# Two gated mixing layers, then feed-forward, pooling and differential attention stages

A Trainium2 kernel in Tile, and a series of changes to it. Each change is traced through the code, then its result is given.

`first_layer` runs once for each of two layers: the tensor engine accumulates split-float32 projections in PSUM, and the scalar, vector and GPSIMD engines normalise, exponentiate and gate the results. The PSUM tags are `mm` with three banks, `mb` with three and `gl` with two, and every `bank` tile fills one bank. `gla`, `moba_pair` and `mem_pair` are generators whose stages are interleaved with the projections by `next` calls. SBUF tiles share slots by tag in the pools `p1` and `t1`; a tile takes its slot at its first write, after every reader of an earlier holder is done, and tiles of one tag are first written in code order. Weight chunks stream in through `take` and `prefetch`, and the second block then runs the feed-forward, pooling and attention stages.

## The inputs

The reference program's inputs, by name, type and shape:

~~~text
x: float32 [1, 256, 1024]
mem: float32 [1, 256, 1024]
g_pre: float32 [2, 1024]
w_in: float32 [2, 1024, 3344]
g_q_moba: float32 [2, 64]
g_k_moba: float32 [2, 64]
w_gate_up: float32 [2, 16, 128]
b_gate_up: float32 [2, 128]
g_gla_out: float32 [2, 64]
g_mem: float32 [2, 1024]
w_mem_kv: float32 [2, 1024, 512]
g_q_mem: float32 [2, 64]
g_k_mem: float32 [2, 64]
w_out: float32 [2, 1024, 1024]
meta_tokens_2: float32 [16, 1024]
ffn_norm_pre_2: float32 [2, 2, 1024]
ffn_norm_post_2: float32 [2, 2, 1024]
ffn_w1_2: float32 [2, 2, 1024, 2816]
ffn_w3_2: float32 [2, 2, 1024, 2816]
ffn_w2_2: float32 [2, 2, 2816, 1024]
mix_norm_pre_2: float32 [2, 1024]
mix_norm_post_2: float32 [2, 1024]
pool_w_2: float32 [1, 4, 256, 256]
pool_b_2: float32 [1, 4, 256]
pool_scale_2: float32 [1, 1024]
attn_w_qkv_2: float32 [1, 1024, 3072]
attn_w_o_2: float32 [1, 1024, 1024]
attn_lambda_q1_2: float32 [1, 64]
attn_lambda_k1_2: float32 [1, 64]
attn_lambda_q2_2: float32 [1, 64]
attn_lambda_k2_2: float32 [1, 64]
attn_subln_2: float32 [1, 128]
~~~

## The kernel

This version passes the check below. Parts that the changes do not touch are left out, as marked.

~~~python
import math
from contextlib import ExitStack, contextmanager, nullcontext
import numpy as np
import concourse.bass as bass
import concourse.tile as tile
from concourse import mybir
F32 = mybir.dt.float32
F32R = mybir.dt.float32r
U32 = mybir.dt.uint32
AF = mybir.ActivationFunctionType
OP = mybir.AluOpType
AX = mybir.AxisListType
PSUM = bass.MemoryType.PSUM
D = 1024
S = 256
KD = 8
NMETA = 16
L2 = NMETA + S
FF = 2816
KF = FF // 128
EPS = 1e-6
CH = 8
WB = 6
RB = 4
ST = 1024
BIG = 1e30
LAMBDA_INIT = 0.8 - 0.6 * math.exp(-0.3)
C_QA, C_KA, C_VA, C_GA, C_QB, C_KB, C_VB, C_GB, C_RB, C_QM, C_GM = (
    0, 512, 1024, 1536, 2048, 2176, 2304, 2560, 2816, 2832, 3088)
def block(name, idx, k, c, w=128):
    return [(name, idx, 128 * k, c + 128 * n) for n in range(w // 128)]
def plan_in(l):
    p = []
    for k in range(0, KD, 2):
        for j in (k, k + 1):
            p += block("w_in", (l,), j, C_VB, 256)
            p += block("w_in", (l,), j, C_QM, 256)
        for j in (k, k + 1):
            p += block("w_in", (l,), j, C_QB)
            p += block("w_in", (l,), j, C_KB)
    return p
def plan_cols(name, idx, cols, nk):
    p = []
    for c in cols:
        for k in range(nk):
            p += block(name, idx, k, c)
    return p
def plan_kouter(name, idx, cols, ks):
    p = []
    for k in ks:
        for c in cols:
            p += block(name, idx, k, c)
    return p
WOUT_ORDER = ((4, 5, 0, 1, 2, 3, 6, 7), (4, 5, 6, 7, 0, 1, 2, 3))
GLA_HEAD = 0
BP = ()
STATS_K = 4
DEFER = 12
AFTER_K = 3
GP_MUL = ()
GP_BD = ()
GATES = (((4, 5), (0, 1), (2, 3), (6, 7)), ((4, 5), (6, 7), (0, 1), (2, 3)))
WOUT_GROUPS = ((0, 1, 2), (3, 4, 5), (6, 7))
WO_GROUPS = ((0, 1, 2), (3, 4, 5, 6), (7,))
def plan_mem(l):
    p = []
    for k in range(KD):
        p += block("w_mem_kv", (l,), k, 0, 512)
    return p
# ... lines 70 to 84 left out
NG = 3
def plan_ffn(i, j):
    p = []
    for k in range(KD):
        for m in range(NG):
            p += block("ffn_w1_2", (i, j), k, 128 * m)
            p += block("ffn_w3_2", (i, j), k, 128 * m)
    for m in range(NG, KF):
        p += plan_cols("ffn_w1_2", (i, j), (128 * m,), KD)
        p += plan_cols("ffn_w3_2", (i, j), (128 * m,), KD)
    p += plan_cols("ffn_w2_2", (i, j), [128 * m for m in range(KD)], KF)
    return p
def plan_pool():
    p = []
    for g in range(4):
        for k in range(2):
            p += block("pool_w_2", (0, g), k, 0, 256)
    return p
def plan_attn():
    p = plan_kouter("attn_w_qkv_2", (0,), [2048 + 128 * m for m in range(6)], range(KD))
    p += plan_cols("attn_w_qkv_2", (0,), [2048 + 128 * m for m in (6, 7)], KD)
    for m in range(8):
        p += plan_cols("attn_w_qkv_2", (0,), (128 * m, 1024 + 128 * m), KD)
    for g in WO_GROUPS:
        p += plan_kouter("attn_w_o_2", (0,), [128 * m for m in g], range(KD))
    return p
def full_plan():
    p, bounds = plan_first(0) + plan_first(1), []
    for q in (plan_ffn(0, 0), plan_pool(), plan_ffn(0, 1), plan_ffn(1, 0), plan_attn(), plan_ffn(1, 1)):
        p += q
        bounds.append(len(p))
    return p, bounds
def vec_names():
    v = []
    for l in range(2):
        v += [("g_pre", (l,), 8), ("g_mem", (l,), 8), ("ffn_norm_pre_2", (l, 0), 8), ("ffn_norm_pre_2", (l, 1), 8),
              ("ffn_norm_post_2", (l, 0), 8), ("ffn_norm_post_2", (l, 1), 8), ("mix_norm_pre_2", (l,), 8),
              ("mix_norm_post_2", (l,), 8), ("g_q_moba", (l,), 1), ("g_k_moba", (l,), 1), ("g_q_mem", (l,), 1),
              ("g_k_mem", (l,), 1), ("b_gate_up", (l,), 1), ("g_gla_out", (l,), 1)]
    v += [("pool_b_2", (0,), 8), ("pool_scale_2", (0,), 8), ("attn_subln_2", (0,), 1)]
    v += [(f"attn_lambda_{n}_2", (0,), 1) for n in ("q1", "k1", "q2", "k2")]
    return v
VEC = {}
NVEC = 0
# ... lines 129 to 131 left out
class Kern:
    def __init__(self, tc, ctx, io):
# ... lines 134 to 136 left out
        P = lambda **k: ctx.enter_context(tc.tile_pool(**k))
# ... lines 138 to 150 left out
        self.vec = self.const.tile([128, NVEC + 512], F32, name="vec")
        nc.sync.dma_start(self.vec, io["vecs"])
        self.h = [self.res.tile([128, L2], F32, name=f"h{k}") for k in range(KD)]
        self.xh = [self.res.tile([128, L2], F32R, name=f"xh{k}") for k in range(KD)]
        self.xl = [self.res.tile([128, L2], F32R, name=f"xl{k}") for k in range(KD)]
# ... lines 156 to 162 left out
    def nm(self, s):
        self.uid += 1
        return f"{s}_{self.uid}"
    def gv(self, name, idx, k=0, w=1):
        o = VEC[name, idx] + k
        return self.vec[:, o:o + w]
    def table(self, name):
        self.tc.keep_in_program_order(self.nc.scalar.preload_act_table_set(name))
    def load_chunk(self, n, pieces=1):
        nc = self.nc
        raw = self.wraw.tile([128, CH * 128], F32, name=self.nm("raw"), tag="raw")
# ... lines 174 to 176 left out
        hi = self.whi.tile([128, CH * 128], F32R, name=self.nm("hi"), tag="hi")
        lo = self.wlo.tile([128, CH * 128], F32R, name=self.nm("lo"), tag="lo")
# ... lines 179 to 184 left out
    def prefetch(self, n, after=()):
        while self.loaded < min(self.nchunk, n + WB):
            with ExitStack() as ctx:
                for i in after:
                    ctx.enter_context(self.tc.issue_after(i.ins))
                self.load_chunk(self.loaded)
            self.loaded += 1
    def take(self, n, name):
        while self.plan[self.pos] is None:
            self.pos += 1
        assert self.plan[self.pos][0] == name, (self.plan[self.pos], name)
        c, o = divmod(self.pos, CH)
        assert o + n <= CH
        if o == 0 or c not in self.chunks:
            if c in self.chunks and any(0 < b - self.pos <= DEFER for b in self.bounds):
                self.deferred = c
            else:
                self.prefetch(c)
        self.pos += n
        hi, lo = self.chunks[c]
        s = slice(128 * o, 128 * (o + n))
        return hi[:, s], lo[:, s]
    def mm3(self, out, a, b, start, stop):
        mm = self.nc.tensor.matmul
        mm(out, a[1], b[0], start=start, stop=False)
        mm(out, a[0], b[1], start=False, stop=False)
        mm(out, a[0], b[0], start=False, stop=stop)
    def mm3s(self, outs, ws, x, start, stop):
        mm = self.nc.tensor.matmul
        for out, w in zip(outs, ws):
            mm(out, w[1], x[0], start=start, stop=False)
            mm(out, w[0], x[0], start=False, stop=False)
        for out, w in zip(outs, ws):
            mm(out, w[0], x[1], start=False, stop=stop)
    @contextmanager
    def psum(self, **tags):
        with self.tc.tile_pool(name=self.nm("psum"), bufs=1, space=PSUM, reuse_waits="tile") as p:
            for t, n in tags.items():
                self.banks[t] = p, n
            yield
        for t in tags:
            del self.banks[t]
    def bank(self, tag="mm"):
        p, n = self.banks[tag]
        return p.tile([128, 512], F32, name=self.nm(tag), tag=tag, bufs=n)
    def consts(self):
        nc, c = self.nc, self.const
        t = lambda n, s, dt=F32: c.tile(s, dt, name=n)
# ... lines 233 to 251 left out
    def consts_first(self, c):
        nc = self.nc
        t = lambda n, s, dt=F32: c.tile(s, dt, name=n)
# ... lines 255 to 276 left out
        d0 = self.t1.tile([128, 512], F32, name="d0", tag="lg", bufs=4)[:, 0:256]
# ... lines 278 to 282 left out
    def rsqrt(self, out, src, eps, n, tmp):
        self.nc.scalar.activation(tmp, src, AF.Ln, bias=eps, scale=1.0)
        self.nc.scalar.activation(out, tmp, AF.Exp, bias=0.0, scale=-0.5)
    def split(self, hi, lo, x):
        self.nc.scalar.copy(hi, x)
        self.nc.vector.tensor_sub(lo, x, hi.bitcast(F32))
    def split_scaled(self, hi, lo, x, g):
        a = self.nc.scalar.activation(hi, x, AF.Copy, scale=g)
        return a, self.nc.vector.scalar_tensor_tensor(lo, x, g, hi.bitcast(F32), op0=OP.mult, op1=OP.subtract)
    def sumsq(self, src, pool, n, tag, eng, qtag="sq"):
        nc = self.nc
        acc = pool.tile([128, n], F32, name=self.nm("acc"), tag=tag, bufs=1)
        for k, x in enumerate(src):
            if k == 0:
                nc.scalar.activation(acc, x, AF.Square)
            else:
                q = pool.tile([128, n], F32, name=self.nm("sq"), tag=qtag, bufs=2)
                nc.scalar.activation(q, x, AF.Square)
                eng.tensor_add(acc, acc, q)
        return acc
    def first_block(self):
        tc, nc = self.tc, self.nc
        with ExitStack() as ctx:
            P = lambda **k: ctx.enter_context(tc.tile_pool(**k))
# ... lines 307 to 309 left out
            self.consts_first(self.c1)
            ctx.enter_context(self.psum(mm=3, mb=3, gl=2))
            for l in range(2):
                self.first_layer(l)
                if l == 0:
                    self.load_meta()
    def mem_prep(self, l):
        nc, p1, t1 = self.nc, self.p1, self.t1
        self.mh, self.ml = [], []
        if l == 0:
            t = p1.tile([128, KD, S], F32, name="memt", tag="ga")
            mt = [t[:, k, :] for k in range(KD)]
            nc.sync.dma_start(t, self.io["memt"].rearrange("k p n -> p k n"))
        else:
            mt = []
            for i, (p, tag) in enumerate(((p1, "att"), (t1, "X"))):
                t = p.tile([128, 4, S], F32, name=self.nm("memt"), tag=tag, bufs=1)
                mt += [t[:, k, :] for k in range(4)]
                nc.sync.dma_start(t, self.io["memt"][4 * i:4 * i + 4].rearrange("k p n -> p k n"))
        for k, m in enumerate(mt):
            hi = p1.tile([128, S], F32R, name=self.nm("mh"), tag=f"mh{k}")
            lo = p1.tile([128, S], F32R, name=self.nm("ml"), tag=f"ml{k}")
            self.split_scaled(hi, lo, m, self.gv("g_mem", (l,), k))
            self.mh.append(hi)
            self.ml.append(lo)
            if l == 0:
                if k == 0:
                    acc = t1.tile([128, S], F32, name="macc", tag="xacc", bufs=1)
                    nc.scalar.activation(acc, m, AF.Square)
                else:
                    q = t1.tile([128, S], F32, name=self.nm("mq"), tag="hsq")
                    nc.scalar.activation(q, m, AF.Square)
                    nc.gpsimd.tensor_add(acc, acc, q)
                self.macc = acc
    def stats(self, acc, r, rc):
        nc, t1 = self.nc, self.t1
        ps = self.bank("mb")
        if r is not None:
            nc.tensor.matmul(ps[:, :S], self.mean, acc, start=True, stop=True)
        for t in range(2):
            nc.tensor.matmul(ps[:, S + 2 * t:S + 2 * t + 2], acc[:, 128 * t:128 * t + 128], self.mean[:, 0:2],
                             start=True, stop=True)
        tmp = t1.tile([128, S + 4], F32, name=self.nm("st"), tag="st", bufs=1)
        o = 0 if r is not None else S
        nc.scalar.activation(tmp[:, o:], ps[:, o:S + 4], AF.Ln, bias=self.eps, scale=1.0)
        if r is not None:
            nc.scalar.activation(r, tmp[:, :S], AF.Exp, bias=0.0, scale=-0.5)
        nc.scalar.activation(rc[:, 0:2], tmp[:, S:].rearrange("p (t two) -> p t two", two=2)[:, :, 0], AF.Exp,
                             bias=0.0, scale=-0.5)
        nc.vector.tensor_scalar(rc[:, 2:4], rc[:, 0:2], 0.125, None, op0=OP.mult)
    def headnorm(self, dst, src, g):
        nc, t1 = self.nc, self.t1
        sq = t1.tile([128, S], F32, name=self.nm("hsq"), tag="hsq")
        nc.scalar.activation(sq, src, AF.Square)
        ps = self.bank("gl")
        nc.tensor.matmul(ps[:, :S], self.blk, sq, start=True, stop=True)
        rr = t1.tile([128, S], F32, name=self.nm("hrr"), tag="hrr")
        self.rsqrt(rr, ps[:, :S], self.eps, S, sq)
        nc.vector.scalar_tensor_tensor(dst, src, g, rr, op0=OP.mult, op1=OP.mult)
    def rows(self, name, x, w, tag="mm"):
        ps = [self.bank(tag) for _ in range(2)]
        for k in range(KD):
            wk = self.take(w, name)
            for t in range(2):
                ts = slice(128 * t, 128 * t + 128)
                self.mm3(ps[t][:, :128 * w], [p[k][:, ts] for p in x], wk, k == 0, k == KD - 1)
            if k % 2 and k < KD - 1:
                yield
        yield ps
    def row_norm(self, src, n, r, r8):
        nc, t1 = self.nc, self.t1
        w = 64 * n
        sq = t1.tile([128, 512], F32, name=self.nm("rsq"), tag="xn", bufs=3)[:, :w]
        nc.scalar.activation(sq, src, AF.Square, scale=r8)
        v, y, a = (t1.tile([128, 8], F32, name=self.nm(q), tag=q)[:, :n] for q in ("rv", "ry", "ra"))
        heads = lambda z: z.rearrange("p (h d) -> p h d", h=n)
        nc.vector.tensor_reduce(v, heads(sq), axis=AX.X, op=OP.add)
        self.rsqrt(y, v, self.eps, n, a)
        nc.vector.tensor_mul(a, y, y)
        nc.vector.scalar_tensor_tensor(a, v, EPS, a, op0=OP.add, op1=OP.mult)
        nc.vector.scalar_tensor_tensor(y, a, -3.0, y, op0=OP.add, op1=OP.mult)
        xn = t1.tile([128, 512], F32, name=self.nm("xn"), tag="xn", bufs=3)[:, :w]
        nc.vector.scalar_tensor_tensor(heads(xn), heads(src), r, y[:, :, None].to_broadcast([128, n, 64]),
                                       op0=OP.mult, op1=OP.mult)
        return xn
    def features(self, xn, n, g, name, tag, bufs=1):
        nc, out = self.nc, []
        for j in range(0, n, 2):
            pb = self.bank(tag)
            for i in range(2):
                for t in range(2):
                    o = 256 * i + 128 * t
                    nc.tensor.transpose(pb[:, o:o + 128], xn[t][:, 128 * (j + i):128 * (j + i) + 128], self.ident)
            f = self.p1.tile([128, 512], F32, name=self.nm(name), tag=f"{name}{j // 2}", bufs=bufs)
            nc.scalar.activation(f, pb, AF.Copy, scale=g)
            out += [f[:, 0:S], f[:, S:]]
        return out
    def sigmoid(self, x):
        nc = self.nc
        a = self.t1.tile([128, 2 * S], F32, name=self.nm("sl"), tag="sl", bufs=1)
        nc.scalar.activation(a, x, AF.Abs)
        nc.scalar.activation(a, a, AF.Exp, bias=0.0, scale=-1.0)
        nc.scalar.activation(a, a, AF.Ln, bias=self.one, scale=1.0)
        nc.vector.scalar_tensor_tensor(a, x, 0.0, a, op0=OP.min, op1=OP.subtract)
        nc.scalar.activation(a, a, AF.Exp)
        return a
    def dense(self, name, xh, xl, n, nk, o=0):
        ps = self.bank()
        for k in range(nk):
            w = self.take(1, name)
            self.mm3(ps[:, :n], w, (xh[k][:, o:o + n], xl[k][:, o:o + n]), k == 0, k == nk - 1)
        return ps
    def mem_kv(self, l):
        nc, p1, t1 = self.nc, self.p1, self.t1
        if l == 0:
            self.rmem = p1.tile([128, 4], F32, name="rmem")
            self.stats(self.macc, None, self.rmem)
        for ps in self.rows("w_mem_kv", (self.mh, self.ml), 4):
            if ps is None:
                yield
        mv = p1.tile([128, 2, S], F32, name=self.nm("mv"), tag="mv", bufs=2)
        xn = []
        for t in range(2):
            nc.scalar.activation(mv[:, t, :], ps[t][:, S:], AF.Copy, scale=self.rmem[:, t:t + 1])
            xn.append(self.row_norm(ps[t][:, :S], 4, self.rmem[:, t:t + 1], self.rmem[:, 2 + t:3 + t]))
        gk = p1.tile([128, 1], F32, name=self.nm("gkm"), tag="gkm", bufs=2)
        nc.vector.tensor_scalar(gk, self.gv("g_k_mem", (l,)), -0.0625, None, op0=OP.mult)
        self.memkv = self.features(xn, 2, gk, "mk", "mb", 2), mv
        yield
    def first_layer(self, l):
        nc, p1, t1 = self.nc, self.p1, self.t1
        h = [t[:, NMETA:] for t in self.h]
        xh = [t[:, NMETA:] for t in self.xh]
        xl = [t[:, NMETA:] for t in self.xl]
        for k in range(KD):
            self.split_scaled(xh[k], xl[k], h[k], self.gv("g_pre", (l,), k))
        acc = self.sumsq(h, t1, S, "xacc", nc.gpsimd if l else nc.vector, "hsq")
        r = p1.tile([128, S], F32, name=self.nm("r"), tag="r")
        rc = p1.tile([128, 4], F32, name=self.nm("rc"), tag="rc")
        gains = p1.tile([128, 3], F32, name=self.nm("gains"), tag="gains")
        for i, (g, c) in enumerate((("g_k_moba", -0.0625), ("g_q_moba", -0.5), ("g_q_mem", -0.5))):
            nc.vector.tensor_scalar(gains[:, i:i + 1], self.gv(g, (l,)), c, None, op0=OP.mult)
        wrb = [t1.tile([128, 128], F32R, name=self.nm("wrb"), tag=f"wrb{i}", bufs=1) for i in range(2)]
# ... lines 453 to 455 left out
        for k2 in range(0, KD, 2):
            if k2 == STATS_K:
                self.stats(acc, r, rc)
            for k in (k2, k2 + 1):
                self.mm3(prb[0:16, :S], [w[:, 16 * k:16 * k + 16] for w in wrb], (xh[k], xl[k]), k == 0, k == KD - 1)
                wv = self.take(4, "w_in")
                for t in range(2):
                    ts = slice(128 * t, 128 * t + 128)
                    self.mm3(pvb[t], (xh[k][:, ts], xl[k][:, ts]), wv, k == 0, k == KD - 1)
            for k in (k2, k2 + 1):
                for p in (pqb, pkb):
                    self.mm3(p[:, :S], self.take(1, "w_in"), (xh[k], xl[k]), k == 0, k == KD - 1)
        rb = t1.tile([128, S], F32, name=self.nm("rb"), tag="qkr", bufs=1)[0:16, :]
        nc.vector.tensor_mul(rb, prb[0:16, :S], r[0:16, :])
        qb = p1.tile([128, S], F32, name=self.nm("qb"), tag="qb")
        kb = p1.tile([128, S], F32, name=self.nm("kb"), tag="kb")
        nc.vector.scalar_tensor_tensor(qb, pqb[:, :S], 32.0 ** -0.5, r, op0=OP.mult, op1=OP.mult)
        nc.vector.tensor_mul(kb, pkb[:, :S], r)
        vb = p1.tile([128, 2, S], F32, name=self.nm("vb"), tag="vb")
        for t in range(2):
            nc.scalar.activation(vb[:, t, :], pvb[t][:, :S], AF.Copy, scale=rc[:, t:t + 1])
        qmr = p1.tile([128, 2, S], F32, name=self.nm("qmr"), tag="qmr")
        for t in range(2):
            nc.vector.tensor_scalar(qmr[:, t, :], pvb[t][:, S:], rc[:, t:t + 1], None, op0=OP.mult)
        gla = self.gla(l, rb, qb, kb, vb)
        for _ in range(GLA_HEAD):
            next(gla)
        def project(tag="mm", at=()):
            for i, ps in enumerate(self.rows("w_in", (xh, xl), 4, tag)):
                next(gla, None)
                if i in at:
                    mem_step()
            return ps
        def heads(ps, i, name, tag):
            xn = [self.row_norm(ps[t], 8, rc[:, t:t + 1], rc[:, 2 + t:3 + t]) for t in range(2)]
            return self.features(xn, 4, gains[:, i:i + 1], name, tag)
        def gates():
            for ms in GATES[l]:
                for m in ms:
                    ps = self.dense("w_in", xh, xl, S, KD)
                    nc.vector.tensor_mul(ga[:, m, :], ps[:, :S], r)
                    if m == ms[0]:
                        yield
                sg = self.sigmoid(ga[:, ms[0]:ms[1] + 1, :].rearrange("p m n -> p (m n)"))
                for i, m in enumerate(ms):
                    nc.gpsimd.tensor_mul(src[m], src[m], ga[:, m, :])
                    nc.vector.tensor_mul(src[m], src[m], sg[:, S * i:S * i + S])
                yield
        def mem_pairs():
            mk, mv = self.memkv
            qm = self.features([self.row_norm(qmr[:, t, :], 4, 1.0, 0.125) for t in range(2)], 2, gains[:, 2:3], "qm",
                               "mb")
            return [self.mem_pair(m, qm[m], mk[m], mv, src) for m in range(2)]
        src = [None] * 8
        mem = mem_pairs() if l else []
        steps = [(0,), (1,), (0,), (0, 1), (1,)]
        def mem_step():
            for i in steps.pop(0) if mem and steps else ():
                next(mem[i])
        ka = heads(project(at=(0, 2)), 0, "ka", "mm")
        mem_step()
        if l == 0:
            self.mem_prep(0)
        qa = heads(project("mb"), 1, "qa", "mb")
        mem_step()
        vps = project(at=(1,))
        va = p1.tile([128, 2, 512], F32, name=self.nm("va"), tag="va")
        for t in range(2):
            nc.scalar.activation(va[:, t, :], vps[t], AF.Copy, scale=rc[:, t:t + 1])
        for _ in gla:
            pass
        src[4:6] = self.gla_out
        ga = p1.tile([128, 8, S], F32, name=self.nm("ga"), tag="ga") if l else None
        def fill(gen, n=1):
            for _ in range(n):
                next(gen, None)
        moba = [self.moba_pair(m, qa[m], ka[m], va, src) for m in range(4)]
        more = gates() if l else self.mem_kv(0)
        for steps in ((0,), (1,), (0,), (2, 0, 1), (3, 1, 2), (2, 3), (3,)):
            for i in steps:
                next(moba[i], None)
            fill(more)
        if l == 0:
# ... lines 539 to 541 left out
            ga = p1.tile([128, 8, S], F32, name=self.nm("ga"), tag="ga")
# ... lines 543 to 550 left out
        if l == 0:
            self.mem_prep(1)
            for _ in self.mem_kv(1):
                pass
        ch, cl = [None] * 8, [None] * 8
        for n, m in enumerate(WOUT_ORDER[l]):
            if l or n > 3:
                ch[m] = p1.tile([128, S], F32R, name=self.nm("ch"), tag=f"mh{m}")
                cl[m] = p1.tile([128, S], F32R, name=self.nm("cl"), tag=f"ml{m}")
            else:
                if n % 2 == 0:
                    c = p1.tile([128, 2 * S], F32R, name=self.nm("ch"), tag=f"qa{n // 2}")
                ch[m] = c[:, S * (n % 2):S * (n % 2) + S]
                cl[m] = p1.tile([128, S], F32R, name=self.nm("cl"), tag=("st0", "st1", "st2", "qe")[n])
            self.split(ch[m], cl[m], src[m])
        for g in WOUT_GROUPS:
            ps = [self.bank("mm" if g[0] == 0 else "mb") for _ in g]
            for n, k in enumerate(WOUT_ORDER[l]):
                for p in ps:
                    self.mm3(p[:, :S], self.take(1, "w_out"), (ch[k], cl[k]), n == 0, n == KD - 1)
            for m, p in zip(g, ps):
                nc.vector.tensor_add(h[m], h[m], p[:, :S])
    def beside(self, out, m, other, name, tag):
        if out[other] is None:
            both = self.p1.tile([128, 2 * S], F32, name=self.nm(name), tag=tag)
            self.both = getattr(self, "both", {})
            self.both[name, other] = both[:, S:]
            out[m] = both[:, 0:S]
        else:
            out[m] = self.both[name, m]
        return out[m]
    def moba_pair(self, m, q, k, va, out):
        nc, p1, t1 = self.nc, self.p1, self.t1
        R = [slice(64 * e, 64 * e + 64) for e in range(2)]
        ps = [self.bank("mb") for _ in range(2)]
        for a, b, qs in ((0, 128, slice(0, 128)), (128, 384, slice(128, 256))):
            for e in range(2):
                nc.tensor.matmul(ps[e][:, a:b], q[R[e], qs], k[R[e], 0:b - a], start=True, stop=True)
        lgs, pts = [], []
        for e in range(2):
            lg = t1.tile([128, 512], F32, name=self.nm("lg"), tag="lg", bufs=4)
            st = t1.tile([128, 4], F32, name=self.nm("sm"), tag="sm", bufs=4)
            for t, (a, b, c) in enumerate(((0, 128, 128), (128, 384, 0))):
                nc.vector.tensor_tensor_reduce(lg[:, a:b], ps[e][:, a:b], self.alibi[:, 2 * m + e, c:256], -1.0, BIG,
                                               OP.add, OP.min, st[:, t:t + 1])
                nc.scalar.activation(lg[:, a:b], lg[:, a:b], AF.Exp, bias=st[:, t:t + 1], scale=-1.0,
                                     accum_out=st[:, 2 + t:3 + t])
            nc.vector.reciprocal(st[:, 2:4], st[:, 2:4])
            for t, (a, b) in enumerate(((0, 128), (128, 384))):
                nc.vector.tensor_scalar(lg[:, a:b], lg[:, a:b], st[:, 2 + t:3 + t], None, op0=OP.mult)
            lgs.append(lg)
        yield
        for lg in lgs:
            pt = self.bank("mb")
            for b in range(3):
                nc.tensor.transpose(pt[:, 128 * b:128 * b + 128], lg[:, 128 * b:128 * b + 128], self.ident)
            pT = t1.tile([128, 512], F32, name=self.nm("pT"), tag="pT", bufs=2)
            nc.scalar.copy(pT[:, :384], pt[:, :384])
            pts.append(pT)
        yield
        po = self.bank("gl")
        for j in range(2):
            for e in range(2):
                nc.tensor.matmul(po[R[e], 128 * j:256], va[:, j, 64 * (2 * m + e):64 * (2 * m + e) + 64],
                                 pts[e][:, 256 * j:256 + 128 * j], start=j == 0, stop=j == 1)
        o = self.beside(out, m, m ^ 1, "oa", f"ka{m // 2}")
        nc.scalar.copy(o, po[:, :S])
        yield
    def mem_pair(self, m, q, k, mv, out):
        nc, p1, t1 = self.nc, self.p1, self.t1
        R = [slice(64 * e, 64 * e + 64) for e in range(2)]
        ps = [self.bank("mb") for _ in range(2)]
        for t in range(2):
            for e in range(2):
                nc.tensor.matmul(ps[e][:, 256 * t:256 * t + 256], q[R[e], 128 * t:128 * t + 128], k[R[e], :],
                                 start=True, stop=True)
        lgs, pts = [], []
        for e in range(2):
            st = t1.tile([128, 4], F32, name=self.nm("sm"), tag="sm", bufs=4)
            nc.vector.tensor_reduce(st[:, 0:2], ps[e].rearrange("p (t n) -> p t n", t=2), axis=AX.X, op=OP.max,
                                    negate=True)
            lg = t1.tile([128, 512], F32, name=self.nm("lg"), tag="lg", bufs=4)
            for t in range(2):
                s = slice(256 * t, 256 * t + 256)
                nc.scalar.activation(lg[:, s], ps[e][:, s], AF.Exp, bias=st[:, t:t + 1], scale=1.0,
                                     accum_out=st[:, 2 + t:3 + t])
            nc.vector.reciprocal(st[:, 2:4], st[:, 2:4])
            for t in range(2):
                s = slice(256 * t, 256 * t + 256)
                nc.vector.tensor_scalar(lg[:, s], lg[:, s], st[:, 2 + t:3 + t], None, op0=OP.mult)
            lgs.append(lg)
        yield
        for lg in lgs:
            pt = self.bank("mb")
            for j in range(2):
                for t in range(2):
                    nc.tensor.transpose(pt[:, 256 * j + 128 * t:256 * j + 128 * t + 128],
                                        lg[:, 256 * t + 128 * j:256 * t + 128 * j + 128], self.ident)
            pT = t1.tile([128, 512], F32, name=self.nm("pT"), tag="pT", bufs=2)
            nc.scalar.copy(pT, pt)
            pts.append(pT)
        yield
        po = self.bank("mb")
        for j in range(2):
            for e in range(2):
                nc.tensor.matmul(po[R[e], 0:256], mv[:, j, 64 * (2 * m + e):64 * (2 * m + e) + 64],
                                 pts[e][:, 256 * j:256 * j + 256], start=j == 0, stop=j == 1)
        o = self.beside(out, 6 + m, 7 - m, "om", "qm0")
        nc.scalar.copy(o, po[:, :S])
        yield
    def gla(self, l, rb, qb, kb, vb):
        nc, p1, t1 = self.nc, self.p1, self.t1
        T1 = lambda n, sh=[128, S], tag=None: t1.tile(sh, F32, name=self.nm(n), tag=tag or n, bufs=1)
        wg = self.vec[0:16, NVEC + 128 * l:NVEC + 128 * l + 128]
        pz = self.bank("gl")
        nc.tensor.matmul(pz[:, :S], wg, rb, start=True, stop=True)
# ... lines 667 to 678 left out
        qe = p1.tile([128, S], F32, name=self.nm("qe"), tag="qe")
# ... lines 680 to 691 left out
        for c in range(3):
            rows = slice(64 * (c % 2), 64 * (c % 2) + 64)
            pu = self.bank("gl")
            nc.tensor.matmul(pu[:, :S], kT[rows, c // 2, :], vb[rows, c // 2, :], start=True, stop=True)
            s = p1.tile([128, S], F32, name=self.nm("st"), tag=f"st{c}")
            nc.vector.tensor_mul(s, pu[:, :S], self.hmask)
# ... lines 698 to 701 left out
        TS = (32, 16, 8, 4, 2, 1)
        X = T1("X", [128, 6, S])
        for n, T in enumerate(TS):
            bb = b.rearrange("p (c t) -> p c t", t=2 * T)
            nc.vector.tensor_sub(X[:, n, :].rearrange("p (c t) -> p c t", t=2 * T), bb,
# ... lines 707 to 718 left out
        att = p1.tile([128, 8, 128], F32, name=self.nm("att"), tag="att")
        for g in range(8):
            nc.scalar.activation(att[:, g, :], self.ident, AF.Copy, scale=dc[:, g:g + 1])
        def prepare(n):
            T = TS[n]
            v = X[:, n, :].rearrange("p (c u t) -> p c u t", u=2, t=T)
            for u, src in ((0, kb), (1, qb)):
                (nc.gpsimd if u in GP_MUL else nc.vector).tensor_mul(
                    v[:, :, u, :], v[:, :, u, :], src.rearrange("p (c u t) -> p c u t", u=2, t=T)[:, :, u, :])
            bd = t1.tile([128, 4, S // 2], F32, name=self.nm("bd"), tag="lg", bufs=4)
            (nc.gpsimd if n in GP_BD else nc.vector).tensor_tensor(
                bd.rearrange("p h (c t) -> p h c t", t=T),
                v[:, None, :, 1, :].to_broadcast([128, 4, S // (2 * T), T]),
                self.hm4[:, :, None, None].to_broadcast([128, 4, S // (2 * T), T]), op=OP.mult)
            return bd
        def finish(n, bd):
            T = TS[n]
            ps = self.bank("gl")
            for t in range(2):
                nc.tensor.matmul(ps[:, 256 * t:256 * t + 256], X[:, n, 128 * t:128 * t + 128],
                                 bd[:, :, 64 * t:64 * t + 64], start=True, stop=True)
            nc.vector.copy_predicated(
                att.rearrange("p g (c u t) -> p g c u t", u=2, t=T)[:, :, :, 1, :],
                self.lmask[T].bitcast(U32)[:, None, :, :].to_broadcast([128, 8, 64 // T, T]),
                ps.rearrange("p (g c t) -> p g c t", g=8, t=T))
        bd = None
        for n in range(7):
            last, bd = bd, (prepare(n) if n < 6 else None)
            if n:
                finish(n - 1, last)
            yield
        ob = []
        for p in range(2):
# ... lines 752 to 760 left out
            raw = t1.tile([128, S], F32, name=self.nm("obr"), tag="qkr", bufs=1)
            nc.vector.tensor_copy(raw, po[:, :S])
            o = p1.tile([128, S], F32, name=self.nm("ob"), tag=("qb", "kb")[p])
# ... lines 764 to 767 left out
    def load_meta(self):
        for k in range(KD):
            self.nc.sync.dma_start(self.h[k][:, :NMETA], self.io["metat"][k])
    def rsq(self, out, src, eps, tmp):
        self.nc.scalar.activation(tmp, src, AF.Ln, bias=eps, scale=1.0)
        self.nc.scalar.activation(out, tmp, AF.Exp, bias=0.0, scale=-0.5)
    def boundary(self, fg, pss, g, after, lo=0, cols=False):
        nc, t2 = self.nc, self.t2
        R = lambda t: t[:, lo:]
        W = lambda nme, b=1: t2.tile([128, L2], F32, name=self.nm(nme), tag=nme, bufs=b)
        s, tmp = W("s"), W("ms")
        self.rsq(R(s), pss[:, lo:L2], self.eps, R(tmp))
        acc = W("acc")
        for k in range(KD):
            h = self.h[k]
            with self.tc.issue_after(add.ins) if k else nullcontext():
                (nc.gpsimd if k in BP else nc.vector).tensor_mul(R(fg[k]), R(fg[k]), R(s))
            add = nc.vector.tensor_add(R(h), R(h), R(fg[k])) if k == 0 else add
            if k:
                nc.vector.tensor_add(R(h), R(h), R(fg[k]))
            ins = self.split_scaled(R(self.xh[k]), R(self.xl[k]), R(h), g(k))
            if k == AFTER_K:
                last = ins
            if k == 0:
                nc.scalar.activation(R(acc), R(h), AF.Square)
            else:
                q = W("sq", 2)
                nc.scalar.activation(R(q), R(h), AF.Square)
                nc.gpsimd.tensor_add(R(acc), R(acc), R(q))
        if self.deferred is not None:
            self.prefetch(self.deferred, last)
            self.deferred = None
        return lambda: self.token_scale(acc, after, lo, cols)
    def token_scale(self, acc, after, lo=0, cols=False):
        nc, t2 = self.nc, self.t2
        ph = self.bank("ss")
        r = t2.tile([128, L2], F32, name=self.nm("r"), tag="r")
        tmp = t2.tile([128, L2], F32, name=self.nm("rt"), tag="ms")
        if cols:
            rc = t2.tile([128, 4], F32, name=self.nm("rc"), tag="rc")
            for t, a in enumerate((16, 144)):
                nc.tensor.matmul(ph[:, 2 * t:2 * t + 2], acc[:, a:a + 128], self.mean[:, 0:2], start=True, stop=True)
            nc.tensor.matmul(ph[0:16, 4:6], acc[:, 0:16], self.mean[:, 0:2], start=True, stop=True)
            v = ph[:, 0:6].rearrange("p (t two) -> p t two", two=2)[:, :, 0]
            self.rsq(rc[:, 0:2], v[:, 0:2], self.eps, tmp[:, 0:2])
            self.rsq(rc[0:16, 2:3], v[0:16, 2:3], self.eps[0:16], tmp[0:16, 2:3])
            return rc
        nc.tensor.matmul(ph[:, lo:L2], self.mean, acc[:, lo:], start=True, stop=True)
        self.rsq(r[:, lo:], ph[:, lo:L2], self.eps, tmp[:, lo:])
        if after:
            self.table(after)
        return r
    def branch_out(self, ps, m, gpost, c, lo, st, bias=None, direct=1):
        nc, t2 = self.nc, self.t2
        W = lambda nme, b=1: t2.tile([128, L2], F32, name=self.nm(nme), tag=nme, bufs=b)
        R = lambda t: t[:, lo:]
        fg = W(f"fg{m}")
        q = W("fq", 3) if m else W("facc")
        if bias is None:
            nc.scalar.activation(R(q), ps, AF.Square)
            nc.vector.tensor_scalar(R(fg), ps, gpost, c, op0=OP.mult, op1=OP.mult)
        else:
            scale, b, sg, bg = bias
            nc.scalar.activation(R(q), ps, AF.Square, bias=b, scale=scale)
# ... lines 832 to 840 left out
        if m == KD - 1:
            parts = st["last"][:-2] + [st["acc"]] + st["last"][-2:]
            pss = st["pss"] = self.bank("ss")
            for n, x in enumerate(parts):
                nc.tensor.matmul(pss[:, lo:L2], self.mean, R(x), start=n == 0, stop=n == len(parts) - 1)
    def ffn(self, i, j, scale, lo=0):
# ... lines 847 to 849 left out
        with self.psum(mm=7), self.tc.tile_pool(name=self.nm("ffn"), bufs=1, reuse_waits="tile") as fp:
            fh = [fp.tile([128, L2], F32R, name=self.nm("fh"), tag=f"fh{m}") for m in range(KF)]
            fl = [fp.tile([128, L2], F32R, name=self.nm("fl"), tag=f"fl{m}") for m in range(KF)]
            X = [(self.xh[k][:, lo:], self.xl[k][:, lo:]) for k in range(KD)]
            def act(m, pa, pb):
                W = lambda nme: t2.tile([128, L2], F32, name=self.nm(nme), tag=nme, bufs=2)[:, lo:]
                a, b = W("a"), W("b")
                nc.vector.tensor_mul(a, pa[:, :n], r[:, lo:])
                nc.scalar.activation(a, a, AF.Silu)
                nc.vector.tensor_mul(b, pb[:, :n], r[:, lo:])
                nc.gpsimd.tensor_mul(a, a, b)
                self.split(fh[m][:, lo:], fl[m][:, lo:], a)
# ... lines 862 to 879 left out
    def pool_mixer(self, scale):
# ... lines 881 to 883 left out
        with self.psum(mm=7), self.tc.tile_pool(name="poolp", bufs=1, reuse_waits="tile") as pp:
            m1 = pp.tile([128, 4, 144], F32, name="m1")
            m0 = pp.tile([16, 4, 32], F32, name="m0")
# ... lines 887 to 900 left out
            bs = pp.tile([128, 3, 8], F32, name="bs")
# ... lines 902 to 906 left out
            zt = pp.tile([128, 3, D], F32, name="zt")
# ... lines 908 to 936 left out
    def diff_attention(self, scale):
        nc, t2 = self.nc, self.t2
        st_out = {}
        with self.psum(mm=3, at=4), self.tc.tile_pool(name="dap", bufs=1, reuse_waits="tile") as dp, \
                self.tc.tile_pool(name="dat", bufs=2, reuse_waits="tile") as dt:
            cm = dp.tile([128, L2], F32, name="cm")
# ... lines 943 to 945 left out
            lq = dp.tile([128, 2], F32, name="lq")
# ... lines 947 to 950 left out
            ones = dp.tile([128, 128], F32, name="ones")
# ... lines 952 to 954 left out
            el = dp.tile([128, 2], F32, name="el")
            nc.scalar.activation(el, pl[:, 0:2], AF.Exp)
            nlam = dp.tile([128, 1], F32, name="nlam")
            nc.vector.tensor_sub(nlam, el[:, 1:2], el[:, 0:1])
            nc.vector.tensor_scalar(nlam, nlam, -LAMBDA_INIT, None, op0=OP.add)
            gs = dp.tile([128, 1], F32, name="gs")
            nc.vector.tensor_scalar(gs, self.gv("attn_subln_2", (0,)), 1.0 - LAMBDA_INIT, None, op0=OP.mult)
            X = [(self.xh[k], self.xl[k]) for k in range(KD)]
            vt = dp.tile([128, 3, D], F32, name="vt")
            def vput(m, ps):
                v = dt.tile([128, L2], F32, name=self.nm("v"), tag="v", bufs=4)
                nc.vector.tensor_mul(v, ps[:, :L2], r)
                pt = self.bank("at")
                nc.tensor.transpose(pt[0:16, 256:384], v[:, 0:16], self.ident)
                for t in range(2):
                    nc.tensor.transpose(pt[:, 128 * t:128 * t + 128], v[:, 16 + 128 * t:144 + 128 * t], self.ident)
                c = slice(128 * m, 128 * m + 128)
                nc.scalar.copy(vt[:, 0:2, c], pt[:, 0:256].rearrange("p (t n) -> p t n", t=2))
                nc.scalar.copy(vt[0:16, 2, c], pt[0:16, 256:384])
# ... lines 974 to 984 left out
            def head(m):
                pq = self.dense("attn_w_qkv_2", self.xh, self.xl, S, KD, NMETA)
                q = dt.tile([128, S], F32, name=self.nm("q"), tag="q")
# ... lines 988 to 990 left out
                k = dt.tile([128, L2], F32, name=self.nm("k"), tag="k")
                nc.vector.tensor_mul(k, pk[:, :L2], r)
                yield
                st = dt.tile([128, 8], F32, name=self.nm("st"), tag="st")
                es = [dt.tile([128, 416], F32, name=self.nm("e"), tag=f"e{c}") for c in range(2)]
# ... lines 996 to 1022 left out
                aT = dt.tile([128, 384], F32, name=self.nm("aT"), tag="aT")
                nc.scalar.copy(aT, pt[:, :384])
                am = dt.tile([16, 256], F32, name=self.nm("am"), tag="am")
# ... lines 1026 to 1032 left out
                sq = dt.tile([128, S], F32, name=self.nm("sq"), tag="dsq")
                nc.scalar.activation(sq, po[:, :S], AF.Square)
                o = dt.tile([128, S], F32, name=self.nm("o"), tag="o")
# ... lines 1036 to 1039 left out
                rr = dt.tile([128, S], F32, name=self.nm("rr"), tag="rr")
                self.rsqrt(rr, pn[:, :S], self.eps, S, sq)
                nc.vector.tensor_mul(o, o, rr)
                hi = dp.tile([128, S], F32R, name=self.nm("oh"), tag=f"oh{m}")
                lo = dp.tile([128, S], F32R, name=self.nm("ol"), tag=f"ol{m}")
# ... lines 1045 to 1047 left out
            def wo(g):
                ps = [self.bank("at" if len(g) == 4 else "mm") for _ in g]
                for k in range(KD):
                    for p in ps:
                        self.mm3(p[:, :S], self.take(1, "attn_w_o_2"), (oh[k], ol[k]), k == 0, k == KD - 1)
                    yield
                for m, p in zip(g, ps):
                    self.branch_out(p[:, :S], m, self.gv("mix_norm_post_2", (1,), m), 1.0, NMETA, st_out)
# ... lines 1056 to 1067 left out
    def second_block(self):
        nc, tc = self.nc, self.tc
        with ExitStack() as ctx:
            self.t2 = ctx.enter_context(tc.tile_pool(name="t2", bufs=1, reuse_waits="tile"))
# ... lines 1072 to 1089 left out
            s = t2.tile([128, L2], F32, name="s_last", tag="s")[:, NMETA:]
            t = t2.tile([128, L2], F32, name="t_last", tag="ms")[:, NMETA:]
# ... lines 1092 to 1098 left out
def body(tc, io):
    with ExitStack() as ctx:
        K = Kern(tc, ctx, io)
        K.first_block()
        K.second_block()
def pack(inputs):
    A = {n: np.asarray(v) for n, v in inputs.items()}
# ... lines 1106 to 1130 left out
def kernel(**inputs):
# ... lines 1132 to 1136 left out
    for name, a in pack(inputs).items():
        arrays[f"in_{name}_dram"] = a
        io[name] = nc.dram_tensor(f"in_{name}_dram", a.shape, mybir.dt.from_np(a.dtype), kind="ExternalInput").ap()
    io["out"] = nc.dram_tensor("out_0_dram", (KD, 128, S), F32, kind="ExternalOutput").ap()
# ... lines 1141 to 1146 left out
~~~

## The check

Each version is built for the chip and then run in the instruction-level simulator with its race detector on. The run must end, and the outputs must be finite and agree with the reference within bounds. A version can fail by a data race (a PSUM bank conflict among them), a semaphore race, a deadlock, NaN or inf, wrong values, a read of memory that it has not written, or a refusal by the build. The simulator fills memory that was never written with NaN and refuses most reads of bytes that still belong to an earlier tile. Tile gives a tile its slot at its first write; tiles of one tag take their slots in the order in which the code first writes them, while other ready work may be reordered; a deadlock over slots is found when the kernel is built.

## Change 1, to the kernel above

~~~diff
--- before.py
+++ after.py
@@ -480,11 +480,9 @@
         gla = self.gla(l, rb, qb, kb, vb)
         for _ in range(GLA_HEAD):
             next(gla)
-        def project(tag="mm", at=()):
-            for i, ps in enumerate(self.rows("w_in", (xh, xl), 4, tag)):
+        def project(tag="mm"):
+            for ps in self.rows("w_in", (xh, xl), 4, tag):
                 next(gla, None)
-                if i in at:
-                    mem_step()
             return ps
         def heads(ps, i, name, tag):
             xn = [self.row_norm(ps[t], 8, rc[:, t:t + 1], rc[:, 2 + t:3 + t]) for t in range(2)]
@@ -512,13 +510,18 @@
         def mem_step():
             for i in steps.pop(0) if mem and steps else ():
                 next(mem[i])
-        ka = heads(project(at=(0, 2)), 0, "ka", "mm")
+        kps = project()
+        mem_step()
+        ka = heads(kps, 0, "ka", "mm")
         mem_step()
         if l == 0:
             self.mem_prep(0)
-        qa = heads(project("mb"), 1, "qa", "mb")
+        qps = project("mb")
         mem_step()
-        vps = project(at=(1,))
+        qa = heads(qps, 1, "qa", "mb")
+        mem_step()
+        vps = project()
+        mem_step()
         va = p1.tile([128, 2, 512], F32, name=self.nm("va"), tag="va")
         for t in range(2):
             nc.scalar.activation(va[:, t, :], vps[t], AF.Copy, scale=rc[:, t:t + 1])
~~~

The change takes the `mem_step` calls out of `project` and places five of them between the projections and the `heads` calls, one of them between `qps` and `qa`. Two things are to be checked: whether the five calls still run every stage of both `mem_pair` generators, and whether the `lg` slots and `mb` banks held across `project("mb")` can be released without waiting on later-written tiles.

`steps` has five entries and each `mem_step` pops one. The calls stand after `kps`, `ka`, `qps`, `qa` and `vps`. Entries 1, 3 and 4 advance generator 0, entries 2, 4 and 5 advance generator 1, and `mem_pair` has three `yield`s, so all six stages run. In layer 0 `mem` is `[]` and the calls do nothing.

The first `project` takes `gla` through `n` = 0 and 1, so `lg` is written in the order `bd`(0), `bd`(1), four `lg` of the pairs, `bd`(2) to `bd`(5). `finish(n - 1, last)` reads the older `bd` and not the new one, so the four `lg` get all four slots.

In `mb` the order is the pairs' four `ps`, two `qps`, pair 0's two `pt`, then `features`' `pb`. The `Exp` reads empty the `ps`; `qps` takes two banks and leaves the third for each `pt` in turn, emptied by `nc.scalar.copy(pT, pt)`. These transposes free two `lg` slots, enough for `bd`(2) and `bd`(3), whose slots `finish` then frees for `bd`(4) and `bd`(5), and `row_norm` frees `qps`. `bd`(2) waits for a `pt` that is written later in the code, but neither that `pt` nor `qps` needs `bd`(2), so the waits end.

Verdict: it passes the check.

Result: the version passed the check.

## Change 2, on top of change 1

~~~diff
--- before.py
+++ after.py
@@ -510,15 +510,13 @@
         def mem_step():
             for i in steps.pop(0) if mem and steps else ():
                 next(mem[i])
-        kps = project()
-        mem_step()
-        ka = heads(kps, 0, "ka", "mm")
+        ka = heads(project(), 0, "ka", "mm")
         mem_step()
         if l == 0:
             self.mem_prep(0)
-        qps = project("mb")
         mem_step()
-        qa = heads(qps, 1, "qa", "mb")
+        qa = heads(project("mb"), 1, "qa", "mb")
+        mem_step()
         mem_step()
         vps = project()
         mem_step()
@@ -562,7 +560,7 @@
                 cl[m] = p1.tile([128, S], F32R, name=self.nm("cl"), tag=f"ml{m}")
             else:
                 if n % 2 == 0:
-                    c = p1.tile([128, 2 * S], F32R, name=self.nm("ch"), tag=f"qa{n // 2}")
+                    c = p1.tile([128, 2 * S], F32R, name=self.nm("ch"), tag=f"ka{n // 2}")
                 ch[m] = c[:, S * (n % 2):S * (n % 2) + S]
                 cl[m] = p1.tile([128, S], F32R, name=self.nm("cl"), tag=("st0", "st1", "st2", "qe")[n])
             self.split(ch[m], cl[m], src[m])
~~~

The change regroups the `mem_step` calls around the two `heads` calls and gives layer 0's paired `ch` tile `c` the tags `ka0` and `ka1`. Two things are to be checked: whether every read of `src[0]` to `src[3]` in `ka0` and `ka1` can finish before `c` takes those slots, and whether `gla`'s `bd` can get an `lg` slot while both `mem_pair` generators hold theirs.

`beside` places `src[0]` and `src[1]` in `ka0`, `src[2]` and `src[3]` in `ka1`. `WOUT_ORDER[0]` begins 4, 5, 0, 1, so the first `c` receives `src[4]` and `src[5]` in `ka0`, the second `src[0]` and `src[1]` in `ka1`. The first `c` thus waits for splits written later in the code, of `src[0]` and `src[1]`, and the second for those of `src[2]` and `src[3]`. These last, at `n` = 4 and 5, write `mh2`, `ml2`, `mh3`, `ml3`, whose earlier tiles `mem_kv(1)` reads without any `c`. Ready work may be reordered, so the splits run 2 and 3, then 0 and 1, then 4 and 5. The chain ends.

In layer 1 the pairs hold all four `lg` slots when `prepare(2)` asks for one. Pair 0 frees two by transposing into `pt`, which follow the two banks of `project("mb")` and two `pb` in `mb`. Each `pb` needs `qa`'s two `xn`; these use the tag `xn`, where the second can take a slot that `tensor_reduce` releases. Nothing there needs `lg`, so `bd`(2) to `bd`(5) get theirs.

Verdict: it passes the check.

Result: the version passed the check.

## Change 3, on top of change 2

~~~diff
--- before.py
+++ after.py
@@ -388,7 +388,7 @@
         nc.vector.tensor_mul(a, y, y)
         nc.vector.scalar_tensor_tensor(a, v, EPS, a, op0=OP.add, op1=OP.mult)
         nc.vector.scalar_tensor_tensor(y, a, -3.0, y, op0=OP.add, op1=OP.mult)
-        xn = t1.tile([128, 512], F32, name=self.nm("xn"), tag="xn", bufs=3)[:, :w]
+        xn = t1.tile([128, 512], F32, name=self.nm("xn"), tag="lg", bufs=4)[:, :w]
         nc.vector.scalar_tensor_tensor(heads(xn), heads(src), r, y[:, :, None].to_broadcast([128, n, 64]),
                                        op0=OP.mult, op1=OP.mult)
         return xn
@@ -560,7 +560,7 @@
                 cl[m] = p1.tile([128, S], F32R, name=self.nm("cl"), tag=f"ml{m}")
             else:
                 if n % 2 == 0:
-                    c = p1.tile([128, 2 * S], F32R, name=self.nm("ch"), tag=f"ka{n // 2}")
+                    c = p1.tile([128, 2 * S], F32R, name=self.nm("ch"), tag=f"qa{n // 2}")
                 ch[m] = c[:, S * (n % 2):S * (n % 2) + S]
                 cl[m] = p1.tile([128, S], F32R, name=self.nm("cl"), tag=("st0", "st1", "st2", "qe")[n])
             self.split(ch[m], cl[m], src[m])
~~~

The change moves `row_norm`'s `xn` into the four-slot `lg` tag and returns `c` to the tags `qa0` and `qa1`. Two things are to be checked: whether `qa0` and `qa1` have had their last read when `c` is first written, and whether the `lg` slots that `qa`'s `xn` needs are released without waiting on an `mb` bank written after `features`' `pb`.

In `moba_pair` the first stage reads `q`, four matmuls per pair, and the step tuple starts pairs 0 to 3 before the loop over `WOUT_ORDER[l]`. None of these matmuls reads `c`, so `qa0` and `qa1` are released and the first place holds.

In layer 1, `ka` is complete before the two `mem_step` calls that run the first stage of both pairs. Each pair writes two `lg`, so all four slots are theirs once `bd`(1) and `ka`'s two `xn` are done. `project("mb")` then reaches `prepare(2)`, whose `bd` is next in the tag; `qa`'s two `xn` come after it.

Pair 0 gives up `lg` only through its transposes into `pt`. In `mb` the order is the two banks of `project("mb")`, two `pb` of `features`, then two `pt`. A `pb` is written by transposes of both `xn`. So `bd`(2) waits for an `lg` slot, the slot for `pt`, `pt` for `pb`, `pb` for `xn`, and `xn` stands behind `bd`(2) for the same four slots. The circle is closed and `bd` never gets its slot.

Verdict: it deadlocks.

Result: the version deadlocked.

~~~text
DeadlockException: Deadlock detected!
Tile bd_561_2631 (needed by I-2632, InstTensorTensor from kernel.py::730) is waiting for a slot of tag 'lg' of pool 't1' (bufs=4); all of that tag's slots are held by lg_547_2573, lg_549_2581, lg_553_2595, lg_555_2603.
Tile sl_677_3157 (needed by I-3158, InstActivation from kernel.py::410) is waiting for a slot of tag 'sl' of pool 't1' (bufs=1); all of that tag's slots are held by sl_652_3028.
Tile hi_737_3449 (needed by I-3451, InstTensorCopy from kernel.py::182) is waiting for a slot of tag 'hi' of pool 'whi' (bufs=6); all of that tag's slots are held by hi_675_3128, hi_691_3212, hi_701_3263, hi_707_3311, hi_711_3343, hi_734_3419.
[cut]
~~~

## Change 4, on top of change 1

~~~diff
--- before.py
+++ after.py
@@ -379,7 +379,7 @@
     def row_norm(self, src, n, r, r8):
         nc, t1 = self.nc, self.t1
         w = 64 * n
-        sq = t1.tile([128, 512], F32, name=self.nm("rsq"), tag="xn", bufs=3)[:, :w]
+        sq = t1.tile([128, 512], F32, name=self.nm("rsq"), tag="pT", bufs=2)[:, :w]
         nc.scalar.activation(sq, src, AF.Square, scale=r8)
         v, y, a = (t1.tile([128, 8], F32, name=self.nm(q), tag=q)[:, :n] for q in ("rv", "ry", "ra"))
         heads = lambda z: z.rearrange("p (h d) -> p h d", h=n)
@@ -388,7 +388,7 @@
         nc.vector.tensor_mul(a, y, y)
         nc.vector.scalar_tensor_tensor(a, v, EPS, a, op0=OP.add, op1=OP.mult)
         nc.vector.scalar_tensor_tensor(y, a, -3.0, y, op0=OP.add, op1=OP.mult)
-        xn = t1.tile([128, 512], F32, name=self.nm("xn"), tag="xn", bufs=3)[:, :w]
+        xn = t1.tile([128, 512], F32, name=self.nm("xn"), tag="lg", bufs=4)[:, :w]
         nc.vector.scalar_tensor_tensor(heads(xn), heads(src), r, y[:, :, None].to_broadcast([128, n, 64]),
                                        op0=OP.mult, op1=OP.mult)
         return xn
@@ -562,7 +562,7 @@
                 cl[m] = p1.tile([128, S], F32R, name=self.nm("cl"), tag=f"ml{m}")
             else:
                 if n % 2 == 0:
-                    c = p1.tile([128, 2 * S], F32R, name=self.nm("ch"), tag=f"qa{n // 2}")
+                    c = p1.tile([128, 2 * S], F32R, name=self.nm("ch"), tag=f"ka{n // 2}")
                 ch[m] = c[:, S * (n % 2):S * (n % 2) + S]
                 cl[m] = p1.tile([128, S], F32R, name=self.nm("cl"), tag=("st0", "st1", "st2", "qe")[n])
             self.split(ch[m], cl[m], src[m])
@@ -573,15 +573,6 @@
                     self.mm3(p[:, :S], self.take(1, "w_out"), (ch[k], cl[k]), n == 0, n == KD - 1)
             for m, p in zip(g, ps):
                 nc.vector.tensor_add(h[m], h[m], p[:, :S])
-    def beside(self, out, m, other, name, tag):
-        if out[other] is None:
-            both = self.p1.tile([128, 2 * S], F32, name=self.nm(name), tag=tag)
-            self.both = getattr(self, "both", {})
-            self.both[name, other] = both[:, S:]
-            out[m] = both[:, 0:S]
-        else:
-            out[m] = self.both[name, m]
-        return out[m]
     def moba_pair(self, m, q, k, va, out):
         nc, p1, t1 = self.nc, self.p1, self.t1
         R = [slice(64 * e, 64 * e + 64) for e in range(2)]
@@ -616,8 +607,9 @@
             for e in range(2):
                 nc.tensor.matmul(po[R[e], 128 * j:256], va[:, j, 64 * (2 * m + e):64 * (2 * m + e) + 64],
                                  pts[e][:, 256 * j:256 + 128 * j], start=j == 0, stop=j == 1)
-        o = self.beside(out, m, m ^ 1, "oa", f"ka{m // 2}")
+        o = p1.tile([128, S], F32, name=self.nm("oa"), tag=f"oa{m}")
         nc.scalar.copy(o, po[:, :S])
+        out[m] = o
         yield
     def mem_pair(self, m, q, k, mv, out):
         nc, p1, t1 = self.nc, self.p1, self.t1
@@ -658,8 +650,9 @@
             for e in range(2):
                 nc.tensor.matmul(po[R[e], 0:256], mv[:, j, 64 * (2 * m + e):64 * (2 * m + e) + 64],
                                  pts[e][:, 256 * j:256 * j + 256], start=j == 0, stop=j == 1)
-        o = self.beside(out, 6 + m, 7 - m, "om", "qm0")
+        o = p1.tile([128, S], F32, name=self.nm("om"), tag=f"om{m}")
         nc.scalar.copy(o, po[:, :S])
+        out[6 + m] = o
         yield
     def gla(self, l, rb, qb, kb, vb):
         nc, p1, t1 = self.nc, self.p1, self.t1
~~~

The change moves `row_norm`'s `sq` to `pT` and `xn` to `lg`, tags `c` as `ka0` and `ka1`, and replaces `beside` with separate `oa` and `om` tiles. Two things are to be checked: whether `qa`'s `sq` gets a `pT` slot without waiting on a `mem_pair` stage that follows `qa`'s `features` in `mb`, and whether the added tiles fit in SBUF.

In layer 1 the `mem_step` between `qps` and `heads(qps, 1, "qa", "mb")` runs pair 0's second stage, which writes two `pT` tiles. The tag has two slots, and `qa`'s `sq` is its next tile. Pair 0 reads `pT` in its third stage, through the matmuls into `po`. That stage runs in the `mem_step` after `qa`, so in `mb` its `po` follows the two `pb` of `qa`'s `features`.

A `pb` is written by transposes of `xn`; `xn` is scaled by `y`, `y` comes from `v`, and `v` is the `tensor_reduce` of `sq`. So `sq` waits for a `pT` slot, both slots for `po`, `po` for `pb`, `pb` for `xn`, and `xn` for `sq`. The circle is closed. `lg` is not the stop here: pair 0's `pt` precede `pb`, so `bd`(2) receives a freed slot.

The six `oa` and `om` tiles take 256 × 4 = 1024 bytes per partition each, 6144 at one slot apiece. `row_norm` gives up 3 × 2048 = 6144 bytes of `xn`. Space does not decide; the build stops at `sq`.

Verdict: it deadlocks.

Result: the version deadlocked.

~~~text
DeadlockException: Deadlock detected!
Tile rsq_585_2732 (needed by I-2733, InstActivation from kernel.py::383) is waiting for a slot of tag 'pT' of pool 't1' (bufs=2); all of that tag's slots are held by pT_582_2723, pT_584_2730.
Tile sl_708_3297 (needed by I-3298, InstActivation from kernel.py::410) is waiting for a slot of tag 'sl' of pool 't1' (bufs=1); all of that tag's slots are held by sl_681_3161.
Tile hi_743_3455 (needed by I-3457, InstTensorCopy from kernel.py::182) is waiting for a slot of tag 'hi' of pool 'whi' (bufs=6); all of that tag's slots are held by hi_679_3132, hi_696_3217, hi_706_3268, hi_713_3317, hi_717_3349, hi_740_3425.
[cut]
~~~

## Change 5, on top of change 2

~~~diff
--- before.py
+++ after.py
@@ -560,7 +560,7 @@
                 cl[m] = p1.tile([128, S], F32R, name=self.nm("cl"), tag=f"ml{m}")
             else:
                 if n % 2 == 0:
-                    c = p1.tile([128, 2 * S], F32R, name=self.nm("ch"), tag=f"ka{n // 2}")
+                    c = p1.tile([128, 2 * S], F32R, name=self.nm("ch"), tag=f"qa{n // 2}")
                 ch[m] = c[:, S * (n % 2):S * (n % 2) + S]
                 cl[m] = p1.tile([128, S], F32R, name=self.nm("cl"), tag=("st0", "st1", "st2", "qe")[n])
             self.split(ch[m], cl[m], src[m])
~~~

The change returns layer 0's paired `ch` tile `c` from the tags `ka0` and `ka1` to `qa0` and `qa1`, and leaves the order of the `mem_step` calls alone. Two things are to be checked: whether every `moba_pair` read of `qa0` and `qa1` precedes `c`'s first write, and whether layer 1's `qa` tiles wait for the `w_out` matmuls that read `c`.

Layer 0's `features` puts `qa[0]` and `qa[1]` in `qa0`, `qa[2]` and `qa[3]` in `qa1`. `moba_pair` reads `q` in its first stage, four matmuls per pair, and the step tuple starts pairs 0, 1, 2 and 3 at its entries 1, 2, 4 and 5. All of that stands before the loop over `WOUT_ORDER[l]`. Those matmuls take `qa` and `ka` and write `mb`; none reads `c`. At its first write `c`, 512 × 4 = 2048 bytes per partition like the `f` it follows, waits for eight matmuls per slot, and they can all finish.

`mm3` reads `ch` in two of its three matmuls, four values of `k` lie in the two `c` tiles, and the groups hold eight outputs: 64 matmuls read `c`. Each output ends at `n == KD - 1` and is added to its `h[m]`. Layer 1 splits all eight `h[k]` into `xh` and `xl`, and `project("mb")` sums over them before `row_norm` and `features` write `qa0`. That write therefore follows all 64 reads by data, and none of them needs a layer 1 tile.

Verdict: it passes the check.

Result: the version passed the check.

## Change 6, on top of change 2

~~~diff
--- before.py
+++ after.py
@@ -379,7 +379,7 @@
     def row_norm(self, src, n, r, r8):
         nc, t1 = self.nc, self.t1
         w = 64 * n
-        sq = t1.tile([128, 512], F32, name=self.nm("rsq"), tag="xn", bufs=3)[:, :w]
+        sq = t1.tile([128, 512], F32, name=self.nm("rsq"), tag="pT", bufs=2)[:, :w]
         nc.scalar.activation(sq, src, AF.Square, scale=r8)
         v, y, a = (t1.tile([128, 8], F32, name=self.nm(q), tag=q)[:, :n] for q in ("rv", "ry", "ra"))
         heads = lambda z: z.rearrange("p (h d) -> p h d", h=n)
@@ -560,7 +560,7 @@
                 cl[m] = p1.tile([128, S], F32R, name=self.nm("cl"), tag=f"ml{m}")
             else:
                 if n % 2 == 0:
-                    c = p1.tile([128, 2 * S], F32R, name=self.nm("ch"), tag=f"ka{n // 2}")
+                    c = p1.tile([128, 2 * S], F32R, name=self.nm("ch"), tag=f"qa{n // 2}")
                 ch[m] = c[:, S * (n % 2):S * (n % 2) + S]
                 cl[m] = p1.tile([128, S], F32R, name=self.nm("cl"), tag=("st0", "st1", "st2", "qe")[n])
             self.split(ch[m], cl[m], src[m])
~~~

The change moves `row_norm`'s `sq` from `xn` to the two-slot `pT` tag and returns `c` to the tags `qa0` and `qa1`. Two things are to be checked: whether layer 0's `moba_pair` can release `pT` to `mem_kv`'s `sq` without waiting on that call's `features`, and whether no `row_norm` in layer 1 needs `pT` while a `mem_pair` must hold both slots.

In layer 0 each `fill(more)` advances `mem_kv(0)` once; `rows` yields three times before its result, so the fourth `fill` writes the two `sq`. By then the entry `(2, 0, 1)` has run pair 0's third stage and pair 1's second, so pair 1's two `pT` precede the `sq`. They are freed by pair 1's matmuls into `po = self.bank("gl")`. That bank is not in `mb`, where `features("mk")` puts its `pb`, and the matmuls read `va` and `pts`, so pair 1 frees both slots without `mem_kv`. Pair 2's `pT` follow once `tensor_reduce` has read the `sq`.

In layer 1 `row_norm` runs twice each for `qm`, `ka` and `qa`. `mem_step` after `ka` and the next one run first stages, which write no `pT`; pair 0's second stage comes after `heads(project("mb"), 1, "qa", "mb")`. All six `sq` thus precede every `pT` of the layer, and each is released by its `tensor_reduce`. Pair 0's `po` then frees two slots before pair 1's `pT` are written. No `sq` of layer 1 waits for a `mem_pair`.

Verdict: it passes the check.

Result: the version passed the check.
